# A change to a kernel

A Trainium2 kernel in raw Bass. Each change is traced through the code before it is run; then its result is given, and at the end why.

## The inputs

From the reference program:

~~~python
D_MODEL = 1024
BATCH = 1
SEQ = 256
DEPTH = 2
N_MIXERS = 2
N_CONV = (DEPTH + 1) // 2
N_NSA = DEPTH // 2
CONV_WIDTH = 31
HEAD_DIM = 64
N_HEADS = D_MODEL // HEAD_DIM
N_KV = 4
GROUP = N_HEADS // N_KV
CMP_BLOCK = 32
CMP_STRIDE = 16
CMP_HIDDEN = 256
SLC_BLOCK = 64
N_SEL = 16
WINDOW = 512
Q_BLOCK = 32
ROPE_THETA = 10000.0
NSA_IN = N_HEADS * HEAD_DIM + 6 * N_KV * HEAD_DIM + 3 * N_HEADS
N_GROUPS = 4
EXPERTS_PER_GROUP = 8
N_EXPERTS = N_GROUPS * EXPERTS_PER_GROUP
EXPERT_TOPK = 2
D_EXPERT = 512
EXPERT_BLOCK = 256
PLE_DIM = 256
EPS = 1e-6
NEG = -1e30
kernel_name = "hybrid_conv_nsa_hmoe_ple"
_drawn_inputs = setup_inputs
def setup_inputs(seed: int = 0) -> dict:
    key = jax.random.key(seed)
    ks = iter(jax.random.split(key, 40))
    D, F = D_MODEL, D_EXPERT
    def nrm(shape, fan_in):
        return jax.random.normal(next(ks), shape, jnp.float32) * (fan_in ** -0.5)
    def gain(shape):
        return 1.0 + 0.02 * jax.random.normal(next(ks), shape, jnp.float32)
    def small(shape, s=0.02):
        return s * jax.random.normal(next(ks), shape, jnp.float32)
    x = jax.random.normal(next(ks), (BATCH, SEQ, D), jnp.float32)
    p = jax.random.normal(next(ks), (DEPTH, BATCH, SEQ, PLE_DIM), jnp.float32)
    offset = jax.random.randint(next(ks), (BATCH, 1), 0, 1024, dtype=jnp.int32)
    positions = (offset + jnp.arange(SEQ, dtype=jnp.int32)[None, :]).astype(jnp.int32)
    return {
        "x": x, "p": p, "positions": positions,
        "g_mix": gain((DEPTH, D)), "g_ffn": gain((DEPTH, D)), "g_ple": gain((DEPTH, D)),
        "conv_w_pw1": nrm((N_CONV, D, 2 * D), D), "conv_b_pw1": small((N_CONV, 2 * D)),
        "conv_w_dw": nrm((N_CONV, CONV_WIDTH, D), CONV_WIDTH), "conv_b_dw": small((N_CONV, D)),
        "conv_ln_g": gain((N_CONV, D)), "conv_ln_b": small((N_CONV, D)),
        "conv_w_pw2": nrm((N_CONV, D, D), D), "conv_b_pw2": small((N_CONV, D)),
        "nsa_w_in": nrm((N_NSA, D, NSA_IN), D),
        "nsa_q_norm": gain((N_NSA, HEAD_DIM)), "nsa_k_norm": gain((N_NSA, 3, HEAD_DIM)),
        "nsa_cmp_pe": small((N_NSA, 2, CMP_BLOCK, HEAD_DIM), 0.1),
        "nsa_cmp_w1": nrm((N_NSA, 2, CMP_BLOCK * HEAD_DIM, CMP_HIDDEN), CMP_BLOCK * HEAD_DIM),
        "nsa_cmp_w2": nrm((N_NSA, 2, CMP_HIDDEN, HEAD_DIM), CMP_HIDDEN),
        "nsa_w_out": nrm((N_NSA, N_HEADS * HEAD_DIM, D), N_HEADS * HEAD_DIM),
        "moe_w_rg": nrm((DEPTH, D, N_GROUPS), D), "moe_b_rg": small((DEPTH, N_GROUPS), 0.01),
        "moe_w_re": nrm((DEPTH, D, N_EXPERTS), D), "moe_b_re": small((DEPTH, N_EXPERTS), 0.01),
        "moe_w_gate": nrm((DEPTH, N_EXPERTS, D, F), D), "moe_w_up": nrm((DEPTH, N_EXPERTS, D, F), D),
        "moe_w_down": nrm((DEPTH, N_EXPERTS, F, D), F),
        "ple_w_proj": nrm((DEPTH, PLE_DIM, D), PLE_DIM), "ple_w_gate": nrm((DEPTH, D, D), D),
    }
def setup_inputs(seed=0):
    import zlib
    import numpy as np
    out = dict(_drawn_inputs(seed))
    spreads = {}
    factors = {'g_ple': 8.0, 'nsa_q_norm': 8.0, 'nsa_k_norm': 8.0, 'moe_b_rg': 2.769, 'moe_b_re': 4.107}
    for name, (base, spread) in spreads.items():
        noise = np.random.default_rng([zlib.crc32(name.encode()), seed]).standard_normal(out[name].shape)
        drawn = base * np.exp(spread * noise) if base else spread * noise
        out[name] = __import__('jax').numpy.asarray(drawn.astype(out[name].dtype))
    for name, factor in factors.items():
        out[name] = (out[name] * factor).astype(out[name].dtype)
    return out
~~~

## The kernel

This version passes the check below. Parts that the changes do not touch are left out, as marked.

~~~python
from contextlib import ExitStack
import numpy as np
import concourse.bass as bass
from concourse import mybir
ALU = mybir.AluOpType
ACT = mybir.ActivationFunctionType
F32 = mybir.dt.float32
I32 = mybir.dt.int32
AX = mybir.AxisListType
P = 128
DEPTH = 2
D = 1024
T = 256
NT = T // P
KD = D // P
TAPS = 31
HEADS, DH, NKV = 16, 64, 4
CMP_STRIDE, CMP_BLOCK, CMP_HID = 16, 32, 256
NC_ = T // CMP_STRIDE - 1
NG, NE, NEG_E = 4, 32, 8
# ... lines 21 to 29 left out
PW1_PARTS = ((0, 1), (1, 2), (2, 4), (4, 8))
PE_TAPS, STACK = 16, 4
# ... lines 32 to 38 stand in the diff
BGU, BGX, BHT, BY = 4, 5, 6, 7
HELD = NE // 2
H_DVE = [0, 4, 6, 10, 14, 16, 20]
H_ACT = [0, 0, 2, 2, 2, 4, 4]
HN_AT = [1, 2, None, 3, 4, None]
RS_BEFORE = [0, 2, 4, 6, 9, 11]
ROW_MIX, ROW_FFN, ROW_PLE, ROW_BPW1, ROW_BDW, ROW_LNG, ROW_LNB, NROWS = 0, 16, 32, 48, 64, 72, 80, 88
def build(nc, x, p, positions, g_mix, g_ffn, g_ple, conv_w_pw1, conv_b_pw1, conv_w_dw, conv_b_dw,
# ... lines 47 to 49 left out
    with ExitStack() as ctx:
        def sb(name, shape, dt=F32):
            return ctx.enter_context(nc.sbuf_tensor(name, shape, dt))
        def sem(name):
            return ctx.enter_context(nc.semaphore(name))
        PS = ctx.enter_context(nc.psum_tensor("PS", [P, 8, 512], F32))
# ... lines 56 to 59 left out
        xnT = sb("xnT", [P, KD, T])
        ppw = sb("ppw", [P, 4096])
        ident = sb("ident", [P, P])
        ones = sb("ones", [P, P])
        upper = sb("upper", [P, P])
# ... lines 65 to 76 left out
        extc = sb("extc", [P, 1])
# ... lines 78 to 81 left out
        tab = sb("tab", [P, 2, NE], I32)
        A = sb("arena", [P, 4400])
        off = [0]
        def carve(n):
            a = off[0]
            off[0] += n
            assert off[0] <= 4400, off[0]
            return A[:, a:a + n]
# ... lines 90 to 94 left out
        sel = [carve(64).rearrange("p (t s) -> p t s", t=2) for _ in range(2)]
# ... lines 96 to 110 left out
        S4 = carve(4).rearrange("p (t a) -> p t a", t=2)
        W4 = carve(4).rearrange("p (t a) -> p t a", t=2)
# ... lines 113 to 128 left out
        sq = ppw[:, 0:1536]
        wgate3 = ppw[:, 1536:1920].rearrange("p (k c) -> p k c", k=KD)
# ... lines 131 to 137 stand in the diff
        posf = carve(4)
# ... lines 139 to 146 left out
        mk1 = carve(2 * NC_).rearrange("p (t n) -> p t n", t=2)
        pei = carve(256).rearrange("p (s c) -> p s c", s=2)
        peT = carve(32).rearrange("p (s j) -> p s j", s=2)
        h1v = sq[:, 768:1024]
        vcr = carve(256).rearrange("p (g e) -> p g e", g=4)
        w2c = carve(256).rearrange("p (s c e) -> p s c e", s=2, c=2)
        h1T = carve(2 * 128).rearrange("p (c n) -> p c n", c=2)
        kcx = carve(64 * 4).rearrange("p (n e) -> p n e", n=4)
# ... lines 155 to 180 left out
        def dense(buf):
            return buf.rearrange("p (k n) -> p k n", k=KD)
# ... lines 183 to 188 stand in the diff
        cT = hn[:, :, :].rearrange("p t (k q) -> p (t k) q", q=T)
        S = ring[:, 1, :]
# ... lines 191 to 197 left out
        OT = S[:, 0:2048].rearrange("p (k q) -> p k q", k=8)
        Pc = ppw[:, 3072:4096].rearrange("p (t n e) -> p t n e", t=2, n=16)
# ... lines 200 to 203 left out
        kT = xnT[:, :, :].rearrange("p (s g) q -> p s g q", s=2)
        x_in, vec_in, misc_in, emb_in = sem("x_in"), sem("vec_in"), sem("misc_in"), sem("emb_in")
        hb_ok, ln_acc = sem("hb_ok"), sem("ln_acc")
# ... lines 207 to 213 stand in the diff
        pe_step, pool_step = sem("pe_step"), sem("pool_step")
        in_in = [sem(f"in_in{i}") for i in range(5)]
        gu_in = [sem(f"gu_in{i}") for i in range(2)]
        held_in = sem("held_in")
        dn_in = [sem(f"dn_in{i}") for i in range(2)]
        out_st = sem("out_st")
        c_pool, c_dve, c_act = sem("c_pool"), sem("c_dve"), sem("c_act")
# ... lines 221 to 223 left out
        ssq_ok, var_ok, rs_ok, hn_dve, hn_act, tr_ok = sem("ssq_ok"), sem("var_ok"), sem("rs_ok"), sem("hn_dve"), sem("hn_act"), sem("tr_ok")
        xt_dve, xt_act = sem("xt_dve"), sem("xt_act")
        pw1_mm, sig_ok, glu_ok, conv_ok, lnmm, ln_c, ln_sq, ln_r, silu_ok, out_mm = [
            sem(s) for s in ("pw1_mm", "sig_ok", "glu_ok", "conv_ok", "lnmm", "ln_c", "ln_sq",
                             "ln_r", "silu_ok", "out_mm")]
        ptr, pT_ok, pp_mm, pp_ok = sem("ptr"), sem("pT_ok"), sem("pp_mm"), sem("pp_ok")
        rt_mm, rt_d, rt_e, rt_c, rt_pf, rt_s, rt_row, row_dve, row_act, tab_ok = [
            sem(s) for s in ("rt_mm", "rt_d", "rt_e", "rt_c", "rt_pf", "rt_s", "rt_row", "row_dve",
                             "row_act", "tab_ok")]
        sel_ok, wT_ok, wT_free = sem("sel_ok"), sem("wT_ok"), sem("wT_free")
        ga_mm, xg_ok, xt_mm, xgT_ok = sem("ga_mm"), sem("xg_ok"), sem("xt_mm"), sem("xgT_ok")
        gu_mm, sil_ok, h_ok, ht_mm, hT_ok, y_mm, y_ok = [
            sem(s) for s in ("gu_mm", "sil_ok", "h_ok", "ht_mm", "hT_ok", "y_mm", "y_ok")]
        c_bsel, c_bwt = sem("c_bsel"), sem("c_bwt")
        acc_ok = sem("acc_ok")
# ... lines 239 to 243 left out
                                                         sem("gate_ok"), sem("q_mm"))
# ... lines 245 to 256 stand in the diff
        block = ctx.enter_context(nc.Block())
        @block.sync
        def _(sp):
            def cols(w, n):
                return w.rearrange("(k p) n -> p k n", p=P)[:, :, 512 * n:512 * (n + 1)]
            def gate_up_load(L, e, to, g, done):
                sp.dma_start(to, (moe_w_gate, moe_w_up)[g][L, e].rearrange("(p k) f -> p (k f)", k=8)).then_inc(done, 16)
            def down_load(L, e, to, done):
                sp.dma_start(to, moe_w_down[L, e].rearrange("(p k) d -> p (k d)", k=4)).then_inc(done, 16)
# ... lines 266 to 275 left out
            def experts(L):
                def pair(it, held=(None, None)):
# ... lines 278 to 287 stand in the diff
                    sp.dma_start(dense(WB[n]), cols(ple_w_gate[L], n)).then_inc(ple_in[n], 16)
# ... lines 289 to 293 left out
            for i, (c0, c1) in enumerate(PW1_PARTS):
                for g in range(2):
                    w = conv_w_pw1[0].rearrange("(k p) n -> p k n", p=P)[:, :, D * g + P * c0:D * g + P * c1]
                    o = P * (c0 % 4)
                    sp.dma_start(dense(PW1[2 * (c0 // 4) + g])[:, :, o:o + P * (c1 - c0)], w).then_inc(pw1_in[i], 16)
            for n in range(2):
                sp.dma_start(dense(PW2[n]), cols(conv_w_pw2[0], n)).then_inc(w2_in[n], 16)
            expert(0, 0, 0)
            sp.wait_ge(pw1_mm, 4)
            sp.dma_start(bpw2, conv_b_pw2.broadcast_to([P, D])).then_inc(x_in, 16)
# ... lines 304 to 311 left out
            sp.wait_ge(out_mm, 3)
            gate_up_load(0, 1, R1[1], 1, gu_in[1])
            sp.wait_ge(out_mm, 4)
            down_load(0, 1, R1[2], dn_in[1])
            experts(0)
            sp.wait_ge(gu_mm, NE - 1)
            sp.dma_start(dense(R0[0]), cols(nsa_w_in[0], 3)).then_inc(in_in[3], 16)
            sp.wait_ge(wT_free, NE + 1)
# ... lines 320 to 328 stand in the diff
                if n == 0:
                    sp.wait_ge(y_mm, NE - 1)
                sp.dma_start(dense(b), cols(nsa_w_in[0], n)).then_inc(in_in[n], 16)
            sp.wait_ge(pl_mm, 3)
            sp.dma_start(dense(WB[0]), cols(nsa_w_in[0], 1)).then_inc(in_in[1], 16)
# ... lines 334 to 337 left out
            sp.dma_start(wgate3, nsa_w_in[0].rearrange("(k p) n -> p k n", p=P)[:, :, 2560:2608]).then_inc(gate_in, 16)
# ... lines 339 to 342 left out
            sp.dma_start(dense(WB[0]), cols(nsa_w_out[0], 0)).then_inc(in_in[0], 16)
            sp.wait_ge(c1_mm, 1)
            sp.dma_start(dense(WB[1]), cols(nsa_w_out[0], 1)).then_inc(in_in[1], 16)
            expert(1, 0, 0)
            sp.wait_ge(c1_mm, 1)
            down_load(1, HELD + 2, WB[2], held_in)
# ... lines 349 to 359 stand in the diff
                sp.wait_ge(h_dve, H_DVE[6] - 2 + 2 * t)
# ... lines 361 to 363 left out
        def _(pe):
            def norm_T(a, t):
                after_moe, late_tile = a in (2, 5), a in (1, 4) and t == 1
                if not (after_moe or late_tile):
                    pe.wait_ge(hn_act if t else hn_dve, HN_AT[a])
                for k in range(KD):
# ... lines 370 to 373 left out
                    i = pe.transpose(PS[:, 4 + 2 * t + k // 4, (k % 4) * P:(k % 4 + 1) * P],
                                     (h if after_moe or late_tile else hn)[:, t, k * P:(k + 1) * P], ident[:, :])
                    if k % 4 == 3:
# ... lines 377 to 386 stand in the diff
                                  start=start and k == 0, stop=(k == KD - 1))
                i.then_inc(done, 1)
# ... lines 389 to 394 left out
            def embedding_product(L, n, t, c):
                i = pe.matmul(PS[:, 2 * n + t, :], pT2[:, c, t * P:(t + 1) * P],
                              wproj[:, c, 512 * n:512 * (n + 1)], start=(c == 0), stop=(c == 1))
                if c == 1:
                    i.then_inc(pp_mm, 1)
            def router_product(L, t):
                a = 3 * L + 1
                o = PS[:, BGU, 64 * t:64 * t + 36]
                if t == 0:
                    xnT_ready(a, 0, 0)
                    pe.matmul(o, ones[0:1, :], rowb[0:1, 36 * L:36 * (L + 1)], start=True, stop=False)
                for k in range(KD):
                    xnT_ready(a, k, t)
                    i = pe.matmul(o, xnT[:, k, t * P:(t + 1) * P], wr[:, L, k, :], start=(t == 1 and k == 0), stop=(k == KD - 1))
                if t == 1:
                    i.then_inc(rt_mm, 1)
            pe.wait_ge(const_ok, 1)
            pe.wait_ge(vec_in, 16 * N_VEC)
# ... lines 413 to 467 left out
            for t in range(NT):
                for n in range(2):
# ... lines 470 to 473 left out
                    if (t, n) == (1, 1):
# ... lines 475 to 489 stand in the diff
                                      start=(t == 0), stop=(t == NT - 1))
                return i
            def xg_T():
                for c in range(2):
                    i = pe.transpose(PS[:, BGX, Q4 + P * c:Q4 + P * (c + 1)], xg[:, c::2], ident[:, :])
# ... lines 495 to 521 left out
            def moe(L):
                a = 3 * L + 1
                pe.wait_ge(pT_ok, L + 1)
# ... lines 525 to 532 stand in the diff
                embedding_product(L, 1, 1, 0)
                pe.wait_ge(const_ok, 2)
                pe.wait_ge(rt_c, 2 * L + 1)
# ... lines 536 to 544 left out
                def rows(v, bk):
                    for t in range(NT):
                        for s in range(2):
# ... lines 548 to 568 stand in the diff
                    ld = it * 16 + 16 * (NE // 2 * L + 1)
# ... lines 570 to 577 stand in the diff
                        pe.wait_ge(acc_ok, 4 * (L + 1))
                        pe.sem_inc(pe_step, 1)
                        with pe.Fori(0, more) as r:
                            c = before + r + 1
                            pe.wait_ge(X["x_sel"], c)
                            gather(xsel).then_inc(X["x_ga"], 1)
# ... lines 584 to 586 left out
                            pe.wait_ge(gu_in[s], ld * 2)
# ... lines 588 to 596 left out
                    pe.wait_ge(gu_in[s], ld * 2)
                    pe.wait_ge(xgT_ok, gi - 1)
                    gate_up(s, xgT).then_inc(gu_mm, 1)
                    pe.wait_ge(sel_ok, it * 2 + (s + (NE + 2) * L + 2))
                    gather(sel[1 - s]).then_inc(ga_mm, 1)
# ... lines 602 to 668 left out
            for j in range(16):
                for s in range(2):
# ... lines 671 to 681 stand in the diff
                for c in range(2):
                    for g in range(4):
                        for q in range(4):
                            i = pe.matmul(PS[32 * q:32 * q + NC_, 1, 256 + 64 * g:256 + 64 * g + 64], h1T[:, c, 64 + NC_ * g:64 + NC_ * (g + 1)],
                                          w2c[:, 1, c, :], start=(c == 0 and g == 0), stop=(c == 1), skip_group_check=True)
                i.then_inc(kc_mm, 1)
# ... lines 688 to 697 left out
            for b in range(4):
                for kk in range(2):
                    for t in range(NT):
                        hp = 2 * b + kk
                        i = pe.transpose(PS[:, 2 + b, (2 * kk + t) * P:(2 * kk + t + 1) * P],
                                         rotq[:, t, 2 * hp:2 * hp + 2, :], ident[:, :])
                i.then_inc(qt_mm, 1)
            mlp_out()
            pe.wait_ge(qt_act, 2)
# ... lines 707 to 713 stand in the diff
                    pe.wait_ge(s_max, 9 * hp - 1)
                for t in range(NT):
                    for i_ in range(2):
                        r = slice(64 * i_, 64 * i_ + 64)
                        i = pe.matmul(PS[:, 2 * t + i_, 0:256 * (t + 1)], qT[r, hp, t * P:(t + 1) * P],
                                      kT[r, :, g, 0:P * (t + 1)], start=True, stop=True)
                i.then_inc(s_mm, 1)
            def probs_T(hp):
# ... lines 722 to 726 left out
                for n in range(12):
                    i_, s, q = n // 6, (n // 3) % 2, n % 3
# ... lines 729 to 752 left out
            pe.wait_ge(kcT_ok, 2)
            pe.wait_ge(vcr_ok, 1)
# ... lines 755 to 759 left out
                                  kcB[:, hp // 2, :, :].rearrange("p u n -> p (u n)"), start=True, stop=True)
# ... lines 761 to 771 stand in the diff
                if hp < 5:
# ... lines 773 to 777 left out
            for t in range(NT):
                for n in range(2):
                    pe.wait_ge(in_in[n], 32)
                    if (t, n) == (1, 0):
                        embeddings_T(1)
# ... lines 783 to 790 stand in the diff
            g = nc.gpsimd
# ... lines 792 to 812 left out
            def rsqrt(n, x):
                pool.wait_ge(var_ok, n)
                g.tensor_tensor(x, x, nhalf[0:x.shape[0], 0:1].broadcast_to(list(x.shape)), ALU.pow).then_inc(rs_ok, 1)
# ... lines 816 to 828 left out
            def moe(L):
                g0 = (NE + 1) * L
                pool.wait_ge(const_ok, 2)
                pool.wait_ge(rt_s, 2 * L + 2)
# ... lines 833 to 837 left out
                build_wT(curc, wT[0], c_bwt, 3 * g0 + 1, wT_ok)
                with pool.Fori(0, NE // 2) as it:
                    for s in range(2):
                        gi = it * 2 + (s + g0 + 1)
# ... lines 842 to 849 stand in the diff
                            g.tensor_copy(xcurc, curc)
                            pool.drain()
                            with pool.Fori(0, more) as r:
                                c = before + r
                                pool.wait_ge(X["x_done"], c + 1)
                                pool.sem_inc(pool_step, 1)
                                g.tensor_scalar(xcur32, xcur32, float(SLOTS), None, ALU.add).then_inc(x_bld, 1)
                                g.tensor_scalar(xcurc, xcurc, float(SLOTS), None, ALU.add).then_inc(x_bld, 1)
# ... lines 858 to 861 left out
                        pool.wait_ge(ga_mm, gi)
                        pool.sem_inc(pool_step, 1)
                        g.tensor_scalar(cur32, cur32, 256.0, None, ALU.add).then_inc(c_bsel, 1)
                        pool.wait_ge(c_bsel, it * 4 + (2 * s + (2 * NE + 1) * L + 2))
                        pool.sem_inc(pool_step, 1)
                        build_sel(cur32, sel[s], c_bsel, it * 4 + (2 * s + (2 * NE + 1) * L + 2), sel_ok)
                        pool.wait_ge(wT_free, it * 2 + (s + NE * L + 1))
# ... lines 869 to 933 left out
        def _(act):
# ... lines 935 to 950 left out
            def xnT_copy(a, row, t):
                act.wait_ge(tr_ok, 4 * a + 2 * t + 2)
                for k in range(4, KD):
                    i = nc.scalar.activation(xnT[:, k, t * P:(t + 1) * P], PS[:, 5 + 2 * t, (k - 4) * P:(k - 3) * P], ACT.Copy,
                                             scale=vecT[:, row + k:row + k + 1])
# ... lines 956 to 983 left out
            for r, v in ((ROW_MIX, g_mix), (ROW_FFN, g_ffn), (ROW_PLE, g_ple), (ROW_BPW1, conv_b_pw1),
                         (ROW_BDW, conv_b_dw), (ROW_LNG, conv_ln_g), (ROW_LNB, conv_ln_b)):
                rows = v.shape[0] * v.shape[1] // P
# ... lines 987 to 1027 left out
            def moe(L):
                a = 3 * L + 1
                act.wait_ge(ptr, L + 1)
                nc.scalar.copy(pT2, PS[:, 4, :].rearrange("p (c q) -> p c q", c=2)).then_inc(pT_ok, 1)
                def products(n):
                    for t in range(NT):
                        act.wait_ge(pp_mm, 4 * L + 2 * n + t + 1)
                        nc.scalar.copy(pp[:, t, 512 * n:512 * (n + 1)], PS[:, 2 * n + t, :]).then_inc(pp_ok, 1)
# ... lines 1036 to 1043 left out
                nc.scalar.activation(sm[:, 4, :], sm[:, 3, :], ACT.Exp).then_inc(rt_e, 1)
                products(1)
# ... lines 1046 to 1052 stand in the diff
                    nc.scalar.copy(PS[:, ACC + j, :].rearrange("p (t q) -> p t q", t=2),
                                   h[:, :, Q4 * j:Q4 * (j + 1)]).then_inc(acc_ok, 1)
                with act.Fori(0, NE // 2) as it:
                    for s in range(2):
                        n = it * 2 + (s + NE * L + 1)
                        gi = it * 2 + (s + g0 + 2)
# ... lines 1059 to 1066 stand in the diff
                                nc.scalar.copy(xg, PS[:, BGX, 0:Q4]).then_inc(X["x_xg"], 1)
# ... lines 1068 to 1070 left out
                                nc.scalar.copy(ysb, PS[:, BY, 0:Q4]).then_inc(X["x_ysb"], 1)
                        act.wait_ge(gu_mm, n)
                        nc.scalar.activation(gs[64:128, :], PS[0:64, BGU, 0:256], ACT.Silu).then_inc(sil_ok, 1)
                        act.wait_ge(ga_mm, gi)
                        nc.scalar.copy(xg, PS[:, BGX, 0:Q4]).then_inc(xg_ok, 1)
                        act.wait_ge(y_mm, n)
                        nc.scalar.copy(ysb, PS[:, BY, 0:Q4]).then_inc(y_ok, 1)
                act.wait_ge(wT_free, NE * (L + 1) + 1)
# ... lines 1079 to 1089 left out
                for t in range(NT):
                    for n in range(2):
                        act.wait_ge(pl_mm, 4 * L + 2 * t + n + 1)
                        act.wait_ge(rs_ok, RS_BEFORE[a + 1] + t + 1)
                        nc.scalar.activation(hn[:, t, 512 * n:512 * (n + 1)], PS[:, 2 * n + t, :], ACT.Sigmoid,
                                             scale=rstd[:, 1, t:t + 1]).then_inc(pl_sig, 1)
# ... lines 1096 to 1100 left out
            for t in range(NT):
                for s in range(2):
                    act.wait_ge(kv_dve, 2 * t + s + 1)
                    nc.scalar.copy(vv[:, t, s, :], PS[:, 2 + 2 * s + t, 256:512]).then_inc(kv_act, 1)
# ... lines 1105 to 1107 left out
            nc.scalar.activation(gt, PS[:, 6, 0:128].rearrange("p (t c) -> p t c", t=2)[:, :, 0:48], ACT.Sigmoid).then_inc(gate_ok, 1)
            for u in range(2):
                act.wait_ge(xp_mm, u + 1)
                nc.scalar.copy(xp[:, :, :, u, :], PS[:, u, :].rearrange("p (s g e) -> p s g e", s=2, g=4)).then_inc(xp_ok, 1)
            def squares_and_root(i, t, lo, n):
                if i:
                    act.wait_ge(sq_used, i)
                nc.scalar.activation(sq[:, 0:64 * n].rearrange("p (m e) -> p m e", m=n), raw[:, t, lo:lo + n, :], ACT.Square).then_inc(sq_ok, 1)
# ... lines 1116 to 1127 left out
            def kT_copy(b, n):
# ... lines 1129 to 1143 stand in the diff
            act.wait_ge(const_ok, 1)
            for q in range(4):
                i = nc.scalar.copy(vcr[32 * q:32 * q + NC_, :, :], PS[32 * q:32 * q + NC_, 1, 256:512].rearrange("p (g e) -> p g e", g=4))
            i.then_inc(vcr_ok, 1)
            def exps(hp):
# ... lines 1149 to 1151 left out
                for i_ in range(2):
                    for t in range(NT):
                        for s in range(2):
                            n = 4 * i_ + 2 * t + s
                            v = Pb[hp % 3][:, i_, 256 * t + 128 * (t + 1) * s:256 * t + 128 * (t + 1) * (s + 1)]
                            nc.scalar.activation(v, v, ACT.Exp, scale=SCALE, bias=nmx[:, hp % 2, n:n + 1],
                                                 accum_out=sme[:, hp % 2, n:n + 1]).then_inc(s_exp, 1)
            exps(0)
# ... lines 1160 to 1166 stand in the diff
                nc.scalar.copy(OT[:, hp, :], PS[:, 7, 0:256]).then_inc(o_ok, 1)
            for hp in range(8):
                if hp >= 1:
                    heads_out(hp - 1)
                for b in (1, 2):
                    act.wait_ge(t_mm, 3 * hp + b + 1)
                    nc.scalar.copy(pT[:, hp % 2, 512 * b:512 * (b + 1)], PS[:, 4 + b, :]).then_inc(pt_act, 1)
# ... lines 1174 to 1178 left out
        def _(dve):
# ... lines 1180 to 1185 left out
            def bc(ap, dims):
                return ap.broadcast_to(dims)
# ... lines 1188 to 1304 left out
            def moe(L):
# ... lines 1306 to 1349 left out
                v.tensor_reduce(S4.rearrange("p t s -> p s t"), dd2, AX.X, ALU.add).then_inc(rt_s, 1)
                dve.wait_ge(rt_s, 2 * L + 2)
                for b, slots in enumerate((iot, iot256)):
                    for t in range(NT):
                        v.tensor_scalar(dd2[:, b, t, :], slots[:, :], S4[:, t, 1:2], None, ALU.is_equal).then_inc(c_dve, 1)
# ... lines 1355 to 1360 left out
                    if b == 0:
                        dve.wait_ge(rt_pf, 2 * L + 2)
                        link(v.tensor_tensor(excmp[0:32, :], bc(PS[0:32, 4, 256:257], [32, 7]), thr[0:32, :], ALU.is_gt))
                        v.tensor_reduce(extc[0:32, :], excmp[0:32, :], AX.X, ALU.add).then_inc(rt_c, 1)
                g0 = (NE + 1) * L
                dve.wait_ge(misc_in, 16 * N_MISC)
                dve.wait_ge(rt_row, 3 * L + 2)
# ... lines 1368 to 1373 left out
                else:
                    v.tensor_scalar(tab[0:1, 1, :], PS[0:1, 4, 320:352], xtot[0:1, 0:1], None, ALU.add)
# ... lines 1376 to 1382 stand in the diff
                    n = it * 2 + (s + NE * L + 1)
# ... lines 1384 to 1391 stand in the diff
                            xgT_copy(xxgT, L).then_inc(X["x_xgT"], 1)
# ... lines 1393 to 1402 left out
                with dve.Fori(0, HELD // 2 - 1) as it:
                    for s in range(2):
# ... lines 1405 to 1411 stand in the diff
                dve.wait_ge(gu_mm, NE * L + HELD)
                v.tensor_copy(R1[1], WB[1]).then_inc(gu_in[1], 16)
                expert_steps(m, 0)
# ... lines 1415 to 1420 stand in the diff
                dve.wait_ge(wT_free, NE * (L + 1) + 1)
# ... lines 1422 to 1432 left out
                for t in range(NT):
                    for n in range(2):
                        b = 2 * t + n
                        dve.wait_ge(pl_sig, 4 * L + b + 1)
                        if b == 0:
                            dve.wait_ge(pp_ok, 4 * (L + 1))
# ... lines 1439 to 1448 left out
            def reduce_angles(ang, k):
                link(v.tensor_scalar(k, k, MAGIC, None, ALU.add))
                link(v.tensor_scalar(k, k, MAGIC, None, ALU.subtract))
                for part in TWO_PI:
# ... lines 1453 to 1459 stand in the diff
                for rows, dst, k, pos in ((P, trig[:, 0], trk[:, 0], posf[:, 0:1]), (P, trig[:, 1], trk[:, 1], posf[:, 1:2]),
                                          (60, tc2, kc2, posf[0:60, 2:3])):
                    v.tensor_scalar(dst, bc(invb[0:rows, :].unsqueeze(1), [rows, 2, DH // 2]), pos, None, ALU.mult).then_inc(c_dve, 1)
# ... lines 1463 to 1511 left out
            for i_, (t, lo, n) in enumerate(((0, 16, 8), (1, 16, 8), (0, 0, 16), (1, 0, 16))):
# ... lines 1513 to 1518 left out
                dve.wait_ge(root_ok, i_ + 2)
# ... lines 1520 to 1541 left out
            dve.wait_ge(c1_mm, 1)
            xx, t1, sg = sq[:, 0:256], sq[:, 256:512], sq[:, 512:768]
# ... lines 1544 to 1552 stand in the diff
            dve.wait_ge(kc_x, 1)
            link(v.tensor_tensor(kcx[0:60, 1, :], kcx[0:60, 0, :], kcx[0:60, 0, :], ALU.mult))
            link(v.tensor_reduce(mcol[0:60, 0:1], kcx[0:60, 1, :], AX.X, ALU.add))
            v.tensor_scalar(mcol[0:60, 1:2], mcol[0:60, 0:1], 1.0 / DH, EPS, ALU.mult, ALU.add).then_inc(var_ok, 1)
# ... lines 1557 to 1559 left out
            for f in range(2):
                link(v.tensor_tensor(kcx[0:60, 1, 32 * f:32 * f + 32], kcx[0:60, 0, 32 * (1 - f):32 * (1 - f) + 32],
                                     ktab[:, 1, 32 * f:32 * f + 32], ALU.mult))
            link(v.tensor_tensor(kcx[0:60, 3, :], kcx[0:60, 2, :], kcx[0:60, 1, :], ALU.add))
# ... lines 1564 to 1570 stand in the diff
            def maxes(hp):
# ... lines 1572 to 1609 left out
            dve.wait_ge(sc_mm, 1)
            i = v.tensor_tensor(Pc[:, :, :, 0:NC_], PS[:, 7, :].rearrange("p (t m n) -> p t m n", t=NT, m=HEADS)[:, :, :, 0:NC_],
                                bc(mka.unsqueeze(2), [P, NT, HEADS, NC_]), ALU.add)
            i.then_inc(sc_d, 1)
            dve.wait_ge(sc_d, 1)
            pc3 = Pc.rearrange("p t n e -> p (t n) e")[:, :, 0:NC_]
            link(v.tensor_reduce(cst[:, 0, :], pc3, AX.X, ALU.max))
            v.tensor_tensor(pc3, pc3, bc(cst[:, 0, :].unsqueeze(2), [P, 32, NC_]), ALU.subtract).then_inc(sc_d, 1)
            maxes(1)
            factors(0)
            dve.wait_ge(sc_e, 1)
            link(v.tensor_reduce(cst[:, 1, :], pc3, AX.X, ALU.add))
            link(v.reciprocal(cst[:, 2, :], cst[:, 1, :]))
            dve.wait_ge(gate_ok, 1)
# ... lines 1624 to 1631 stand in the diff
                    maxes(hp + 2)
# ... lines 1633 to 1659 left out
~~~

## The check

Each version is built for the chip and then run in the instruction-level simulator with its race detector on. The run must end, and the outputs must be finite and agree with the reference within bounds. A version can fail by a data race, a semaphore race, a deadlock, NaN or inf, wrong values, a read of memory that it has not written, or a refusal by the build. The simulator fills memory that was never written with NaN and refuses most reads of bytes that still belong to an earlier tile.

## Change 1, to the kernel above

~~~diff
--- before.py
+++ after.py
@@ -32,7 +32,7 @@
 RUNS = PE_TAPS // STACK
 DVE_TAPS = TAPS - PE_TAPS
 XW = T + STACK * (RUNS - 1)
-N_VEC, N_MISC, N_ATT = 7, 1 + 8 + 6, 8
+N_VEC, N_MISC, N_ROT, N_ATT = 7, 1 + 8 + 6, 5, 3
 SCALE = DH ** -0.5
 ROPE_THETA = 10000.0
 ACC = 0
@@ -131,7 +131,7 @@
         rot_tmp = ppw[:, 2048:3072]
         tcos = ppw[:, 3072:3840].rearrange("p (t f m e) -> p t f m e", t=2, f=2, m=3)
         gn = ppw[:, 3840:4096].rearrange("p (m e) -> p m e", m=4)
-        invb = carve(DH // 2)
+        invb = ppw[:, 2048:2048 + DH // 2]
         trig = carve(128).rearrange("p (t f e) -> p t f e", t=2, f=2)
         trk = carve(128).rearrange("p (t f e) -> p t f e", t=2, f=2)
         kcB = carve(128).rearrange("p (g u n) -> p g u n", g=NKV, u=2)
@@ -183,6 +183,7 @@
         WB = [wb[:, i, :] for i in range(3)]
         R0 = [ring[:, 0, 4096 * i:4096 * (i + 1)] for i in range(3)]
         R1 = [ring[:, 1, 4096 * i:4096 * (i + 1)] for i in range(3)]
+        HX = [xnT[:, :, :].rearrange("p k q -> p (k q)"), h[:, :, :].rearrange("p t d -> p (t d)")]
         PW1 = [WB[0], WB[1], WB[2], R1[0]]
         PW2 = [R1[1], R1[2]]
         cv0 = ppw[:, 0:KD * (T + TAPS - 1)].rearrange("p (k q) -> p k q", k=KD)
@@ -207,7 +208,7 @@
         pw1_in = [sem(f"pw1_in{i}") for i in range(4)]
         w2_in = [sem(f"w2_in{i}") for i in range(2)]
         ple_in = [sem(f"ple_in{i}") for i in range(2)]
-        att_in, gate_in = sem("att_in"), sem("gate_in")
+        att_in, gate_in, rot_in = sem("att_in"), sem("gate_in"), sem("rot_in")
         tap_mm, dg_ok, wdw_in, root_in, root_ok = sem("tap_mm"), sem("dg_ok"), sem("wdw_in"), sem("root_in"), sem("root_ok")
         xst_act = sem("xst_act")
         x_bld = sem("x_bld")
@@ -245,12 +246,11 @@
         trig_ok, sin_ok = sem("trig_ok"), sem("sin_ok")
         sq_ok, sq_used, rot_ok = sem("sq_ok"), sem("sq_used"), sem("rot_ok")
         s_sclv = sem("s_sclv")
-        c1_mm, c1_x, c1_s, c1_g, c1_t, c1_T, kc_mm, kc_x, kct_mm, kcT_ok, vcr_ok = [
-            sem(s) for s in ("c1_mm", "c1_x", "c1_s", "c1_g", "c1_t", "c1_T", "kc_mm", "kc_x", "kct_mm",
+        c1_mm, c1_d, c1_a, kc_mm, kc_x, kcT_ok, vcr_ok = [
+            sem(s) for s in ("c1_mm", "c1_d", "c1_a", "kc_mm", "kc_x",
                              "kcT_ok", "vcr_ok")]
         qt_mm, qt_act = sem("qt_mm"), sem("qt_act")
-        sc_mm, sc_d, sc_e, sc_p, sct_mm, pct_ok = (sem("sc_mm"), sem("sc_d"), sem("sc_e"), sem("sc_p"),
-                                                   sem("sct_mm"), sem("pct_ok"))
+        sc_mm, sc_d, sc_e, pct_ok = sem("sc_mm"), sem("sc_d"), sem("sc_e"), sem("pct_ok")
         s_mm, s_max, s_exp, s_fac, s_scl, t_mm, pt_dve, pt_act, o_mm, o_ok = [
             sem(s) for s in ("s_mm", "s_max", "s_exp", "s_fac", "s_scl", "t_mm", "pt_dve", "pt_act", "o_mm",
                              "o_ok")]
@@ -278,10 +278,21 @@
                     for s in range(2):
                         expert(L, it * 2 + s, s, it * 2 + (s - 1 + NE * L), held[s])
                 m = HELD // 2
+                spare = moe_w_gate[L, HELD + 3].rearrange("(p k) f -> p (k f)", k=8)
+                sp.wait_ge(rt_mm, L + 1)
+                sp.dma_start(HX[0], spare[:, 0:2048]).then_inc(held_in, 16)
+                sp.wait_ge(hn_dve, HN_AT[3 * L + 1])
+                sp.wait_ge(acc_ok, 4 * (L + 1))
+                sp.dma_start(HX[1], spare[:, 2048:4096]).then_inc(held_in, 16)
                 with sp.Fori(1, m) as it:
                     pair(it)
                 pair(m, (0, 1))
-                pair(m + 1, (2, None))
+                pair(m + 1, (2, 0))
+                if L == 0:
+                    sp.wait_ge(pp_ok, 4)
+                    for i, v in enumerate((nsa_q_norm[0:1, :], nsa_k_norm[0, 1:2, :], nsa_k_norm[0, 2:3, :], nsa_k_norm[0, 0:1, :])):
+                        sp.dma_start(gn[:, i, :], v.broadcast_to([P, DH])).then_inc(rot_in, 16)
+                    sp.dma_start(invb, inv_freq.broadcast_to([P, DH // 2])).then_inc(rot_in, 16)
                 with sp.Fori(m + 2, NE // 2) as it:
                     pair(it)
                 for n in range(2):
@@ -320,9 +331,6 @@
             sp.wait_ge(xgT_ok, NE + 1)
             sp.wait_ge(wT_ok, NE + 1)
             sp.dma_start(pei[0:16, :, :], nsa_cmp_pe[0].rearrange("s (j u) e -> j s (u e)", u=2)).then_inc(att_in, 16)
-            for m, v in enumerate((nsa_q_norm[0:1, :], nsa_k_norm[0, 1:2, :], nsa_k_norm[0, 2:3, :], nsa_k_norm[0, 0:1, :])):
-                sp.dma_start(gn[:, m, :], v.broadcast_to([P, DH])).then_inc(att_in, 16)
-            sp.dma_start(invb, inv_freq.broadcast_to([P, DH // 2])).then_inc(att_in, 16)
             for s in range(2):
                 sp.dma_start(w2c[:, s, :, :], nsa_cmp_w2[0, s].rearrange("(c p) n -> p c n", p=P)).then_inc(att_in, 16)
             for n, b in ((4, R0[1]), (0, R0[2]), (2, WB[2])):
@@ -349,11 +357,11 @@
             down_load(1, 1, R1[2], dn_in[1])
             sp.wait_ge(o_mm, 8)
             embeddings(1)
+            gate_up_load(1, 1, R1[1], 1, gu_in[1])
             sp.wait_ge(out_mm, 7)
             gate_up_load(1, HELD, WB[0], 0, held_in)
             sp.wait_ge(out_mm, 8)
             gate_up_load(1, 1, R1[0], 0, gu_in[1])
-            gate_up_load(1, 1, R1[1], 1, gu_in[1])
             gate_up_load(1, HELD + 1, WB[1], 1, held_in)
             experts(1)
             for t in range(NT):
@@ -377,10 +385,8 @@
                         i.then_inc(tr_ok, 1)
             def xnT_ready(a, k, t):
                 pe.wait_ge(xt_dve if k < 4 else xt_act, 2 * a + t + 1)
-            def tokens_out(w, bank, t, done, a=None, lhs=xnT, start=True, between=None):
+            def tokens_out(w, bank, t, done, a=None, lhs=xnT, start=True):
                 for k in range(KD):
-                    if k == 4 and between is not None:
-                        between()
                     if a is not None:
                         xnT_ready(a, k, t)
                     i = pe.matmul(PS[:, bank, :], lhs[:, k, t * P:(t + 1) * P], w[:, k, :],
@@ -475,15 +481,14 @@
                         pe.wait_ge(pT_ok, 1)
                         norm_T(1, 0)
                     for k in range(KD):
-                        if (t, n, k) == (1, 1, 4):
-                            pe.wait_ge(misc_in, 16 * N_MISC)
-                            router_product(0, 0)
                         pe.wait_ge(silu_ok, KD * t + k + 1)
                         i = pe.matmul(PS[:, 2 * n + t, :], xnT[:, k, t * P:(t + 1) * P], dense(PW2[n])[:, k, :],
                                       start=(k == 0), stop=(k == KD - 1))
                     i.then_inc(out_mm, 1)
-            def gather(lhs):
+            def gather(lhs, between=None):
                 for t in range(NT):
+                    if t == 1 and between is not None:
+                        between()
                     rows = hn[:, t, :].rearrange("q (p j c) -> q j p c", j=4, c=2)
                     for j in range(4):
                         i = pe.matmul(PS[32 * j:32 * j + 32, BGX, 0:Q4].rearrange("q (p c) -> q p c", c=2), lhs[:, t, :], rows[:, j],
@@ -525,8 +530,10 @@
                 pe.wait_ge(h_dve, H_DVE[a] - 2)
                 embedding_product(L, 0, 0, 0)
                 norm_T(a, 1)
+                pe.wait_ge(misc_in, 16 * N_MISC)
+                router_product(L, 0)
+                router_product(L, 1)
                 embedding_product(L, 0, 0, 1)
-                router_product(L, 1)
                 for n, t in ((0, 1), (1, 0)):
                     for c in range(2):
                         embedding_product(L, n, t, c)
@@ -548,21 +555,21 @@
                             i = pe.matmul(PS[:, bk, (2 * s + t) * P:(2 * s + t + 1) * P],
                                           v[:, t, s:s + 1].broadcast_to([P, P]), ident[:, :], start=True, stop=True)
                     return i
+                def extra_rounds():
+                    pe.wait_ge(rt_c, 2 * L + 2)
+                    pe.matmul(PS[0:1, 4, 320:352], extc[0:32, :], upper[0:32, 0:32], start=True, stop=True)
+                    pe.matmul(PS[0:1, 4, 384:416], extc[0:32, :], ident[0:32, 0:32], start=True, stop=True).then_inc(rt_row, 1)
                 g0 = (NE + 1) * L
                 pe.wait_ge(xt_act, 2 * a + 2)
-                pe.wait_ge(rt_s, 2 * L + 1)
-                rows(W4, 7).then_inc(rt_row, 1)
-                embedding_product(L, 1, 1, 1)
+                pe.wait_ge(rt_s, 2 * L + 2)
+                rows(S4, 6).then_inc(rt_row, 1)
                 pe.wait_ge(hn_act, HN_AT[a])
                 pe.wait_ge(sel_ok, (NE + 2) * L + 1)
-                gather(sel[0]).then_inc(ga_mm, 1)
-                pe.wait_ge(rt_c, 2 * L + 2)
-                pe.matmul(PS[0:1, 4, 320:352], extc[0:32, :], upper[0:32, 0:32], start=True, stop=True)
-                pe.matmul(PS[0:1, 4, 384:416], extc[0:32, :], ident[0:32, 0:32], start=True, stop=True).then_inc(rt_row, 1)
+                gather(sel[0], between=extra_rounds).then_inc(ga_mm, 1)
+                embedding_product(L, 1, 1, 1)
                 pe.wait_ge(xg_ok, g0 + 1)
                 xg_T().then_inc(xt_mm, 1)
-                pe.wait_ge(rt_s, 2 * L + 2)
-                rows(S4, 6).then_inc(rt_row, 1)
+                rows(W4, 7).then_inc(rt_row, 1)
                 def one_expert(it, s):
                     n = it * 2 + (s + NE * L + 1)
                     gi = it * 2 + (s + g0 + 2)
@@ -570,8 +577,8 @@
                     e = it * 2 + s
                     pe.wait_ge(tab_ok, L + 1)
                     more = pe.value_load(tab[0:1, 0, bass.ds(e, 1)], min_val=0, max_val=7)
-                    before = pe.value_load(tab[0:1, 1, bass.ds(e, 1)], min_val=0, max_val=64)
                     with pe.If(more > 0):
+                        before = pe.value_load(tab[0:1, 1, bass.ds(e, 1)], min_val=0, max_val=64)
                         pe.wait_ge(xgT_ok, gi - 1)
                         pe.wait_ge(row_act, L + 1)
                         pe.wait_ge(row_dve, L + 1)
@@ -671,11 +678,11 @@
                     i = pe.matmul(PS[64 * s:64 * s + 64, 0, 0:256], Bc[:, s, 60 * j:60 * j + 64], w1[s][:, j, :], start=(j == 0), stop=(j == 15))
             i.then_inc(c1_mm, 1)
             def mlp_out():
-                pe.wait_ge(c1_g, 1)
+                pe.wait_ge(c1_d, 2)
                 for c in range(2):
                     i = pe.transpose(PS[:, 1, P * c:P * (c + 1)], h1v[:, c * P:(c + 1) * P], ident[:, :])
-                i.then_inc(c1_t, 1)
-                pe.wait_ge(c1_T, 1)
+                i.then_inc(c1_mm, 1)
+                pe.wait_ge(c1_a, 2)
                 for c in range(2):
                     i = pe.matmul(PS[0:60, 0, 0:64], h1T[:, c, 0:60], w2c[:, 0, c, :], start=(c == 0), stop=(c == 1))
                 i.then_inc(kc_mm, 1)
@@ -707,7 +714,7 @@
             k_T(2)
             k_T(3)
             pe.wait_ge(kc_x, 2)
-            pe.transpose(PS[:, 0, 384:444], kcx[0:60, 2:4, :], ident[0:60, 0:60]).then_inc(kct_mm, 1)
+            pe.transpose(PS[:, 0, 384:444], kcx[0:60, 2:4, :], ident[0:60, 0:60]).then_inc(kc_mm, 1)
             def scores(hp):
                 g = hp // 2
                 if hp > 0:
@@ -761,11 +768,11 @@
             i.then_inc(sc_mm, 1)
             scores(1)
             scores(2)
-            pe.wait_ge(sc_p, 1)
+            pe.wait_ge(sc_d, 3)
             for t in range(NT):
                 for c in range(4):
                     i = pe.transpose(PS[:, 4 + c // 2, (2 * (c % 2) + t) * P:(2 * (c % 2) + t + 1) * P], Pc[:, t, 4 * c:4 * c + 4, :], ident[:, :])
-            i.then_inc(sct_mm, 1)
+            i.then_inc(sc_mm, 1)
             pe.wait_ge(pct_ok, 2)
             probs_T(0)
             for hp in range(8):
@@ -783,8 +790,7 @@
                     if (t, n) == (1, 1):
                         pe.wait_ge(pT_ok, 2)
                         norm_T(4, 0)
-                    tokens_out(dense(WB[n]), 2 * n + t, t, out_mm, lhs=OT,
-                               between=(lambda: router_product(1, 0)) if (t, n) == (1, 1) else None)
+                    tokens_out(dense(WB[n]), 2 * n + t, t, out_mm, lhs=OT)
             moe(1)
         @block.gpsimd
         def _(pool):
@@ -842,8 +848,8 @@
                         e = it * 2 + s
                         pool.wait_ge(tab_ok, L + 1)
                         more = pool.value_load(tab[0:1, 0, bass.ds(e, 1)], min_val=0, max_val=7)
-                        before = pool.value_load(tab[0:1, 1, bass.ds(e, 1)], min_val=0, max_val=64)
                         with pool.If(more > 0):
+                            before = pool.value_load(tab[0:1, 1, bass.ds(e, 1)], min_val=0, max_val=64)
                             pool.wait_ge(c_bsel, it * 4 + (2 * s + (2 * NE + 1) * L + 1))
                             pool.sem_inc(pool_step, 1)
                             g.tensor_scalar(xcur32, cur32, -256.0, None, ALU.add)
@@ -1046,7 +1052,7 @@
                 g0 = (NE + 1) * L
                 act.wait_ge(ga_mm, g0 + 1)
                 nc.scalar.copy(xg, PS[:, BGX, 0:Q4]).then_inc(xg_ok, 1)
-                act.wait_ge(rt_row, 3 * L + 1)
+                act.wait_ge(rt_row, 3 * L + 3)
                 nc.scalar.copy(wrow, PS[:, 7, :].rearrange("p (a q) -> p a q", a=2)).then_inc(row_act, 1)
                 act.wait_ge(pp_ok, 4 * (L + 1))
                 for j in range(4):
@@ -1059,8 +1065,8 @@
                         e = it * 2 + s
                         act.wait_ge(tab_ok, L + 1)
                         more = act.value_load(tab[0:1, 0, bass.ds(e, 1)], min_val=0, max_val=7)
-                        before = act.value_load(tab[0:1, 1, bass.ds(e, 1)], min_val=0, max_val=64)
                         with act.If(more > 0):
+                            before = act.value_load(tab[0:1, 1, bass.ds(e, 1)], min_val=0, max_val=64)
                             with act.Fori(0, more) as r:
                                 c = before + r + 1
                                 act.wait_ge(X["x_ga"], c)
@@ -1129,15 +1135,15 @@
                 act.wait_ge(qt_mm, n)
                 nc.scalar.copy(kT[:, b // 2, 2 * (b % 2):2 * (b % 2) + 2, :],
                                PS[:, 6 + b % 2, :].rearrange("p (k q) -> p k q", k=2)).then_inc(qt_act, 1)
-            act.wait_ge(c1_x, 1)
-            nc.scalar.activation(sq[:, 512:768], sq[:, 256:512], ACT.Sigmoid, scale=2.0 * float(np.sqrt(2.0 / np.pi))).then_inc(c1_s, 1)
+            act.wait_ge(c1_d, 1)
+            nc.scalar.activation(sq[:, 512:768], sq[:, 256:512], ACT.Sigmoid, scale=2.0 * float(np.sqrt(2.0 / np.pi))).then_inc(c1_a, 1)
             kT_copy(0, 1)
             kT_copy(1, 2)
             for b in range(4):
                 act.wait_ge(qt_mm, 3 + b)
                 nc.scalar.copy(qT[:, 2 * b:2 * b + 2, :], PS[:, 2 + b, :].rearrange("p (k q) -> p k q", k=2)).then_inc(qt_act, 1)
-            act.wait_ge(c1_t, 1)
-            nc.scalar.copy(h1T, PS[:, 1, 0:256].rearrange("p (c n) -> p c n", c=2)).then_inc(c1_T, 1)
+            act.wait_ge(c1_mm, 2)
+            nc.scalar.copy(h1T, PS[:, 1, 0:256].rearrange("p (c n) -> p c n", c=2)).then_inc(c1_a, 1)
             kT_copy(2, 7)
             kT_copy(3, 8)
             act.wait_ge(kc_mm, 2)
@@ -1160,7 +1166,7 @@
             act.wait_ge(sc_d, 2)
             nc.scalar.activation(Pc[:, :, :, 0:NC_], Pc[:, :, :, 0:NC_], ACT.Exp, scale=SCALE).then_inc(sc_e, 1)
             exps(1)
-            act.wait_ge(sct_mm, 1)
+            act.wait_ge(sc_mm, 2)
             nc.scalar.copy(PcT[:, 0:2, :], PS[:, 4, :].rearrange("p (k q) -> p k q", k=2)).then_inc(pct_ok, 1)
             def heads_out(hp):
                 act.wait_ge(o_mm, hp + 1)
@@ -1376,7 +1382,7 @@
                 v.tensor_copy(tab[0:1, 0, :], PS[0:1, 4, 384:416]).then_inc(tab_ok, 1)
                 dve.wait_ge(xt_mm, g0 + 1)
                 xgT_copy(xgT, L).then_inc(xgT_ok, 1)
-                dve.wait_ge(rt_row, 3 * L + 3)
+                dve.wait_ge(rt_row, 3 * L + 1)
                 v.tensor_copy(srow, PS[:, 6, :].rearrange("p (a q) -> p a q", a=2)).then_inc(row_dve, 1)
                 dve.wait_ge(tab_ok, L + 1)
                 def expert_steps(it, s):
@@ -1384,8 +1390,8 @@
                     gi = it * 2 + (s + g0 + 2)
                     e = it * 2 + s
                     more = dve.value_load(tab[0:1, 0, bass.ds(e, 1)], min_val=0, max_val=7)
-                    before = dve.value_load(tab[0:1, 1, bass.ds(e, 1)], min_val=0, max_val=64)
                     with dve.If(more > 0):
+                        before = dve.value_load(tab[0:1, 1, bass.ds(e, 1)], min_val=0, max_val=64)
                         with dve.Fori(0, more) as r:
                             c = before + r + 1
                             dve.wait_ge(X["x_xt"], c)
@@ -1405,7 +1411,7 @@
                         expert_steps(it, s)
                 m = HELD // 2
                 expert_steps(m - 1, 0)
-                dve.wait_ge(held_in, 48 * (L + 1))
+                dve.wait_ge(held_in, 80 * (L + 1))
                 dve.wait_ge(gu_mm, NE * L + HELD - 1)
                 v.tensor_copy(R0[0], WB[0]).then_inc(gu_in[0], 16)
                 expert_steps(m - 1, 1)
@@ -1415,6 +1421,9 @@
                 dve.wait_ge(y_mm, NE * L + HELD + 1)
                 v.tensor_copy(R0[2], WB[2]).then_inc(dn_in[0], 16)
                 expert_steps(m, 1)
+                for i_ in range(2):
+                    i = v.tensor_copy(R1[0][:, 2048 * i_:2048 * (i_ + 1)], HX[i_])
+                i.then_inc(gu_in[1], 16)
                 with dve.Fori(m + 1, NE // 2) as it:
                     for s in range(2):
                         expert_steps(it, s)
@@ -1453,7 +1462,7 @@
                     link(v.scalar_tensor_tensor(out=ang, in0=k, scalar=-part, in1=ang, op0=ALU.mult, op1=ALU.add))
             def trig_args():
                 dve.wait_ge(misc_in, 16 * N_MISC)
-                dve.wait_ge(att_in, 16 * N_ATT)
+                dve.wait_ge(rot_in, 16 * N_ROT)
                 link(v.tensor_copy(posf[:, 0:2], posi[:, 0:2]))
                 link(v.tensor_copy(posf[0:60, 2:3], posi[0:60, 2:3]))
                 tc2, kc2 = tcc[0:60, 0:64].rearrange("p (f e) -> p f e", f=2), tcc[0:60, 64:128].rearrange("p (f e) -> p f e", f=2)
@@ -1544,9 +1553,9 @@
             link(v.tensor_copy(xx, PS[:, 0, 0:256]))
             link(v.tensor_tensor(t1, xx, xx, ALU.mult))
             link(v.tensor_scalar(t1, t1, 0.044715, 1.0, ALU.mult, ALU.add))
-            v.tensor_tensor(t1, t1, xx, ALU.mult).then_inc(c1_x, 1)
-            dve.wait_ge(c1_s, 1)
-            v.tensor_tensor(h1v, xx, sg, ALU.mult).then_inc(c1_g, 1)
+            v.tensor_tensor(t1, t1, xx, ALU.mult).then_inc(c1_d, 1)
+            dve.wait_ge(c1_a, 1)
+            v.tensor_tensor(h1v, xx, sg, ALU.mult).then_inc(c1_d, 1)
             dve.wait_ge(kc_mm, 1)
             link(v.tensor_copy(kcx[0:60, 0, :], PS[0:60, 0, 0:64]))
             v.tensor_copy(kcx[0:60, 1, :], kcx[0:60, 0, :]).then_inc(kc_x, 1)
@@ -1564,7 +1573,7 @@
             v.tensor_tensor(kcx[0:60, 2, :], kcx[0:60, 2, :], kcx[0:60, 1, :], ALU.add).then_inc(kc_x, 1)
             dve.wait_ge(kc_x, 2)
             link(v.memset(kcB, 0.0))
-            dve.wait_ge(kct_mm, 1)
+            dve.wait_ge(kc_mm, 3)
             for u in range(2):
                 r = slice(64 * u, 64 * u + 64)
                 v.tensor_copy(kcB[r, :, u, 0:NC_], PS[r, 0, 384:444].rearrange("p (g n) -> p g n", g=NKV)).then_inc(kcT_ok, 1)
@@ -1624,8 +1633,8 @@
             link(v.tensor_tensor(cst[:, 2, :].rearrange("p (t n) -> p t n", t=2), cst[:, 2, :].rearrange("p (t n) -> p t n", t=2),
                                  gt.rearrange("p t (n b) -> p t n b", b=3)[:, :, :, 0], ALU.mult))
             link(v.tensor_tensor(pc3, pc3, bc(cst[:, 2, :].unsqueeze(2), [P, 32, NC_]), ALU.mult))
-            v.tensor_tensor(Pc[:, :, :, 0:NC_], Pc[:, :, :, 0:NC_], bc(mk1.unsqueeze(2), [P, 2, 16, NC_]), ALU.mult).then_inc(sc_p, 1)
-            dve.wait_ge(sct_mm, 1)
+            v.tensor_tensor(Pc[:, :, :, 0:NC_], Pc[:, :, :, 0:NC_], bc(mk1.unsqueeze(2), [P, 2, 16, NC_]), ALU.mult).then_inc(sc_d, 1)
+            dve.wait_ge(sc_mm, 2)
             v.tensor_copy(PcT[:, 2:4, :], PS[:, 5, :].rearrange("p (k q) -> p k q", k=2)).then_inc(pct_ok, 1)
             for hp in range(8):
                 if hp < 6:
~~~

### Trace

1. The hunks, in order.
   - Constants: `N_ATT` goes 8 to 3 and `N_ROT` is 5.
   - `invb` moves from the arena to `ppw[:, 2048:2080]`.
   - `HX` views `xnT` and `h`. There is a new semaphore `rot_in`. The `c1_*`, `kc*` and `sc*` semaphores are merged.
   - `experts`: two half loads of expert `HELD + 3`'s gate go into `HX`, `pair(m + 1, (2, 0))` is used, and the `gn`/`invb` loads sit after that pair.
   - The `R1[1]` load for layer 1 moves above `out_mm` 7.
   - `between` moves from `tokens_out` to `gather`, and the router's t=0 half moves into `moe`.
   - S4 rows, extra rounds and W4 rows are reordered on `rt_row`.
   - `before` is loaded inside `If` on four engines.
   - DVE waits `held_in` 80 per layer and copies `HX` into `R1[0]`. `trig_args` waits `rot_in`.

2. DMA counts. `att_in` keeps `pei` (1) and `w2c` (2), which is 3. `rot_in` gets four `gn` rows and `invb`, which is 5. `held_in` had 48 per layer, and two new 16s make 80. DVE's target is 80 in layer 0 and 160 in layer 1. The full sum is required, so no partial DMA can satisfy it. Layer 1's loads are issued only during or after attention, long after the wait for 80.

3. Is `xnT` free when `HX[0]` lands? SP waits `rt_mm` L+1, incremented by the last t=1 router matmul. The t=0 router product and the transposes' evacuations come before it through `xnT_ready`. After that point `moe` gathers from `hn`, and embedding products read `pT2`. `HX[0]` is [128, 8*256=2048] fp32, and the source slice is 2048 wide. `kT` in layer 1 also views `xnT`, but norm 4 has overwritten it by then.

4. Is `h` free for `HX[1]`? Its readers are the statistics, the `hn` scalings, PE's `late_tile` transposes and the ACT copies into the ACC banks. The transposes precede `rt_mm`. The DVE scaling is covered by `hn_dve` 2 or 4. ACT's copies end at `acc_ok` 4(L+1), later in ACT's strict FIFO than its own scaling. The residual lives in PSUM through the experts, and `h` is rewritten only after them by engines ordered behind DVE's copy. That closes.

5. Can SP's new wait on `acc_ok` hang? ACT needs `pp_ok`, `ga_mm` and `rt_row` 3L+3. None needs pair 1's loads: experts 0 and 1 were loaded before `experts(L)`. The layer 1 embedding loads also come first. No cycle is visible.

6. Expert 19, by hand. m=8, so pair 9 holds experts 18 (down) and 19 (gate). Expert 19 uses slot 1, gate in `R1[0]`. The earlier reader is expert 17, `gu_mm` 18. DVE copies after `expert_steps(8, 1)`, with no explicit `gu_mm` wait. Is it covered? That step forms expert 17's h from the silu, and ACT's silu waits `gu_mm` n = 16+1+1 = 18. Overflow rounds precede the main gate-up on PE, so they are covered as well. The step's own wait line is left out, but its product cannot be formed without that silu.

7. `gu_in[1]` for expert 19: 16 from SP's up load and 16 from DVE, total 32, matching `ld * 2`. DVE increments after expert 17's wait has passed. Only the second copy increments, but DVE is strict FIFO, so the first has finished. How `expert` treats held 0 with s=1 is left out; for expert 16 the same value skips a gate load. The destination halves 0:2048 and 2048:4096 match the two source halves.

8. `rt_row` now: 1 is S4, 2 the extra rounds, 3 W4. DVE `srow` waits 3L+1, the table waits 3L+2 and ACT `wrow` waits 3L+3. All match. PE waits `rt_s` 2L+2 for S4, which implies the earlier value for W4.

9. Does ACT's order deadlock with the delayed `embedding_product(L, 1, 1, 1)`? ACT's `products(1)` waits for `pp_mm` 4L+4, now produced after the first gather. That gather waits `hn_act`. The lines after `products(1)` are the `ga_mm` wait, `wrow` and ACC copies, so none scales `hn`. The ACT scaling therefore stands earlier, and the gather can proceed. `sel_ok` comes from DVE and Pool after `rt_e`, which ACT issues before `products(1)`. PE then reaches product (1,1), ACT continues to `xg_ok`, and PE transposes and writes W4. No cycle.

10. Banks. S4 rows use bank 6, whose t=1 transposes were read before the router's `xnT_ready`. `pe.wait_ge(xt_act, 2 * a + 2)` covers bank 7. `extra_rounds` starts in bank 4 while the gather's group is open in bank 5. The Trainium skill's PSUM page says `first_mm` clears only its own bank and quadrants, so the gather's partial sums survive. The bank 4 read by DVE precedes `rt_c` 2L+2, and the rank matmul stands before the gather in left-out lines. Product (1,1) stays open in bank 3, which nothing else touches.
    The first bank 6 and bank 7 expert writes need h from DVE and silu from ACT, issued after `srow` and `wrow`.

11. Router t=0 now directly before t=1 in bank 4. t=1's start clears bits of t=0's finished columns, not data. Bank 4's transposes were evacuated by `xt_dve` 2a+1. `misc_in` is waited before both.

12. Are the `gn`/`invb` bytes free under `pp_ok` 4? They lie in `ppw` above 2048. `cv0` reached column 2288, but the convolution is over. If projection weights lie in the upper half, their last product precedes `pp_ok` 4. Definitions are left out. `rot_tmp` overlaps `invb`; rotation needs trig values that consume it first. The arena carves after `invb` shift 32 columns; their neighbours are not visible.

13. Merged counters: `c1_mm` 1, 2; `c1_d` 1, 2; `c1_a` 1, 2; `kc_mm` 1 (k), 2 (v), 3 (transpose); `sc_d` 1, 2, 3; `sc_mm` 1, 2. Each has one incrementing engine, and each wait names the right value. `trig_args` consumes only `rot_in` and `misc_in` data.

14. `before` is used only inside each `If`, after `tab_ok`. The `R1[1]` load follows `o_mm` 8. `OT` occupies columns 0:2048, outside 4096:8192, and probabilities are dead once the last value products finish. The rest of that ring half is left out.

15. No fault follows from the printed lines. The riskiest new access is the DVE copy into `R1[0]` from `HX`, closed by `held_in` 80(L+1) and by `gu_mm` 18 through the silu. Residual doubt lies in the shifted arena and the hidden `ppw` and `S` layouts. The forecast is that it passes.

Verdict before the run: it passes the check (chance of passing: 80 in 100).

### Result

The version failed with a data race.

~~~text
RaceCondition: Single-core race (core 0)
WRITE(arena) without proper synchronization with prior op READ(arena) which is Pool instruction #372, but this WRITE is only synchronized with Pool instructions through #364.
Prior Instruction I-3085 :  PL TensorScalarPtr out=[dt.float32@arena_set+1024:[[4400, 128], [1, 512]]] in=[dt.float32@arena_set:[[4400, 128], [1, 512]], dt.float32@arena_set+2336:[[4400, 128], [1, 1]]] op0=AluOpType.is_equal reverse0=False op1=AluOpType.bypass reverse1=False apply_transpose=False is_tensor_scalar_addr=False is_scalar_tensor_tensor=False is_tensor_tensor_scan=False negate_second_output=False  update:S[c_bwt]++1
Current Instruction I-5226 : DVE TensorCopy wait:S[rot_in]>=80 out=[dt.float32@arena_set+384:[[4400, 128], [1, 2]]] in=[dt.int32@posi_set:[[4, 128], [1, 2]]]  update:S[c_dve]++1
~~~

## Trying a fix

The message sets DVE's first copy in `trig_args`, two columns of `posf` at arena 384 behind `rot_in` 80, against Pool's read #372 of arena 0 to 511; DVE is ordered only through Pool #364. The read feeds an `is_equal` counted by `c_bwt`, likely a `wT` build comparing the slot row `srow`. `trig`, `trk` and `kcB` take 384 columns, so `posf` lies inside that row. Before, DVE waited for `att_in`, whose loads SP issued after `wT_ok` NE + 1, layer 0's last build. Change 1 replaced that wait by `rot_in`, whose loads are issued mid-experts and carry no such order. The repair must supply the Pool edge. Waiting for `wT_ok` inside `trig_args` does so directly and leaves the early loads in place; delaying them would undo them. SP's other dropped edges are `wT_free`, which DVE awaits itself in `moe`, and DVE's own `xgT_ok`.

~~~diff
--- before.py
+++ after.py
@@ -1464,4 +1464,5 @@
                 dve.wait_ge(misc_in, 16 * N_MISC)
                 dve.wait_ge(rot_in, 16 * N_ROT)
+                dve.wait_ge(wT_ok, NE + 1)
                 link(v.tensor_copy(posf[:, 0:2], posi[:, 0:2]))
                 link(v.tensor_copy(posf[0:60, 2:3], posi[0:60, 2:3]))
~~~

Layer 0 makes one `wT` build before the loop and NE inside it, so `wT_ok` reaches NE + 1 after the read named in the message. SP already uses this count. Layer 1's increments come later from the same Pool engine, so the threshold stays safe. Pool's last build needs only expert progress that precedes the trig work, so no cycle appears. The main risk is a second fault in the hidden `ppw`, arena or ring layouts, or in layer 1. Chance of passing: 77 in 100.

The patched version passed the check.

The run confirms that the missing order behind Pool's last build was the fault; the patched version was not run on a chip. The patch cures it and keeps the early loads, giving up any overlap of `trig_args` with that build. "SP's other dropped edges are `wT_free`" and `xgT_ok` omits `sp.wait_ge(gu_mm, NE - 1)`, which also stood earlier. The cycle argument guesses at where `trig_args` is called. The count of NE builds inside the loop, on which the threshold NE + 1 rests, also leans on left-out lines. No other place shows a needed mend.

## Why change 1 failed

The rule comes from the message: a write needs an order after the earlier read. `att_in` carried it through SP. The message shows that no other wait of DVE does, likely because no product consumes the last build.

On a chip the two engines are equally unordered. The reported read likely feeds only the unused last build. Whether that build's late write hits live attention data depends on left-out carves; not run, so harm is unclear.

The trace in hindsight. Step 13 stopped short at "`trig_args` consumes only `rot_in` and `misc_in` data." That speaks of the loaded data alone; the step took it as enough, and assumed the swapped wait carried nothing else. Step 2 likewise recounted `att_in` and `rot_in` without asking what stood before each DMA. The printed hunk shows `sp.wait_ge(wT_ok, NE + 1)` above the removed `gn` and `invb` loads, with only the `pei` load between, and the new loads stand without it. `A = sb("arena", ...)` with `carve`, and `posf = carve(4)`, show that DVE's first writes there go to the arena; that those words are shared with the experts' data is shown by the message, since the lines that restart the carving are left out.

Step 12 asked about the bytes in `ppw`, and for the arena only about an unseen 32-word shift. The shift was not the fault; the lost order was. Step 15's forecast of a pass was false. It named the copy from `HX` as the riskiest access, which the run does not blame. The patched version passes with that copy unchanged.

To carry over. When a wait is moved to a semaphore whose DMAs are issued earlier, list every wait that stood before the old DMAs, and check that each write after the new wait is still ordered after the old users of its bytes, and each read after the write it needs, including a last loop trip whose result nobody consumes.
